# Routing the last expert tile's down weights and the final-stage broadcast rows through different staging buffers

A Trainium2 kernel in raw Bass, reviewed for correctness before it was run.

## The reference

~~~python
import jax, jax.numpy as jnp
from jax import lax
import numpy as np
D_MODEL = 1024
BATCH = 1
SEQ = 128
DEPTH = 1
DEC_BATCH = 1
DEC_SEQ = 512
PAST_LEN = 128
GRID_W = 64
D_RNN = 1024
N_LRU_BLOCKS = 16
LRU_BLOCK = D_RNN // N_LRU_BLOCKS
CONV_W = 4
LRU_C = 8.0
N_HEADS = 16
HEAD_DIM = 64
D_ATT = N_HEADS * HEAD_DIM
WIN_H = 8
WIN_W = 16
Q_BLOCK_W = WIN_W
K_BLOCK_W = 2 * WIN_W
CTX_Q_BLOCK = 128
N_EXPERTS = 16
N_GROUPS = 4
EXPERTS_PER_GROUP = N_EXPERTS // N_GROUPS
TOP_K = 2
D_EXPERT = 512
N_MOD = 6
D_IN = 2 * D_RNN + 3 * D_ATT + 2 * D_MODEL
EPS = 1e-6
NEG_INF = -1e30
kernel_name = 'hybrid_rglru_natten_moe_prefix_step'
def rms_norm(x, g):
    xf = x.astype(jnp.float32)
    y = xf * lax.rsqrt(jnp.mean(xf * xf, axis=-1, keepdims=True) + EPS)
    return (y * g.astype(jnp.float32)).astype(x.dtype)
def modulation(cvec, w_ada, b_ada):
    m = jax.nn.silu(cvec) @ w_ada + b_ada
    m = m.reshape(m.shape[:-1] + (1, N_MOD, D_MODEL))
    return tuple(m[..., i, :] for i in range(N_MOD))
def modulate(x, g, shift, scale):
    return rms_norm(x, g) * (1 + scale) + shift
def in_projection(h, w_in):
    p = h @ w_in
    b, t = p.shape[:2]
    x_rnn, gate_rnn, q, k, v, gates = jnp.split(
        p, [D_RNN, 2 * D_RNN, 2 * D_RNN + D_ATT, 2 * D_RNN + 2 * D_ATT, 2 * D_RNN + 3 * D_ATT], axis=-1)
    heads = lambda z: z.reshape(b, t, N_HEADS, HEAD_DIM)
    return x_rnn, gate_rnn, heads(q), heads(k), heads(v), gates
def conv_centred(u, w, b):
    t = u.shape[1]
    up = jnp.pad(u, ((0, 0), (CONV_W // 2, CONV_W - 1 - CONV_W // 2), (0, 0)))
    y = b
    for j in range(CONV_W):
        y = y + up[:, j:j + t] * w[j]
    return y
def _linear_combine(e1, e2):
    a1, b1 = e1
    a2, b2 = e2
    return a1 * a2, a2 * b1 + b2
def lru_direction(u, w_a, b_a, w_x, b_x, lam, h0, reverse):
    if reverse:
        u = jnp.flip(u, axis=1)
    b, t, _ = u.shape
    ub = u.reshape(b, t, N_LRU_BLOCKS, LRU_BLOCK)
    r = jax.nn.sigmoid(jnp.einsum('btnc,ncd->btnd', ub, w_a).reshape(b, t, D_RNN) + b_a)
    i = jax.nn.sigmoid(jnp.einsum('btnc,ncd->btnd', ub, w_x).reshape(b, t, D_RNN) + b_x)
    log_a = -LRU_C * jax.nn.softplus(-lam.astype(jnp.float32)) * r.astype(jnp.float32)
    a = jnp.exp(log_a)
    inp = jnp.sqrt(-jnp.expm1(2.0 * log_a)) * (i * u).astype(jnp.float32)
    inp = inp.at[:, 0].add(a[:, 0] * h0.astype(jnp.float32))
    _, h = lax.associative_scan(_linear_combine, (a, inp), axis=1)
    h_final = h[:, -1]
    if reverse:
        h = jnp.flip(h, axis=1)
    return h.astype(u.dtype), h_final.astype(u.dtype)
def rglru_branch(x_rnn, gate_rnn, h0, conv_w, conv_b, lru_wa, lru_ba, lru_wx, lru_bx, lru_lam):
    u = conv_centred(x_rnn, conv_w, conv_b)
    h_f, fin_f = lru_direction(u, lru_wa[0], lru_ba[0], lru_wx[0], lru_bx[0], lru_lam[0], h0[:, 0], False)
    h_b, fin_b = lru_direction(u, lru_wa[1], lru_ba[1], lru_wx[1], lru_bx[1], lru_lam[1], h0[:, 1], True)
    y = (h_f + h_b) * jax.nn.gelu(gate_rnn)
    return y, jnp.stack([fin_f, fin_b], axis=1)
def context_attention(q, k, v):
    b, p_len, h, hd = q.shape
    n_qb = p_len // CTX_Q_BLOCK
    qb = jnp.moveaxis((q * HEAD_DIM ** -0.5).reshape(b, n_qb, CTX_Q_BLOCK, h, hd), 1, 0)
    def block(qi):
        s = jnp.einsum('bqhd,bkhd->bhqk', qi, k).astype(jnp.float32)
        p = jax.nn.softmax(s, axis=-1).astype(v.dtype)
        return jnp.einsum('bhqk,bkhd->bqhd', p, v)
    o = lax.map(block, qb)
    return jnp.moveaxis(o, 0, 1).reshape(b, p_len, h * hd)
def neighbourhood_attention(q, k, v, k_ctx, v_ctx, rpb):
    b, t, h, hd = q.shape
    rows = t // GRID_W
    kh = min(WIN_H, rows)
    n_cb = GRID_W // Q_BLOCK_W
    n_keys = kh * K_BLOCK_W
    cb = jnp.arange(n_cb)
    key_cols = jnp.clip(cb * Q_BLOCK_W - WIN_W // 2, 0, GRID_W - K_BLOCK_W)[:, None] + jnp.arange(K_BLOCK_W)
    q_cols = cb[:, None] * Q_BLOCK_W + jnp.arange(Q_BLOCK_W)
    q_start = jnp.clip(q_cols - WIN_W // 2, 0, GRID_W - WIN_W)
    kc = key_cols[:, None, :]
    col_valid = (kc >= q_start[..., None]) & (kc < q_start[..., None] + WIN_W)
    dc_idx = jnp.clip(kc - q_cols[..., None] + WIN_W - 1, 0, 2 * WIN_W - 2)
    mask = jnp.broadcast_to(col_valid[:, None, :, None, :],
                            (n_cb, 1, Q_BLOCK_W, kh, K_BLOCK_W)).reshape(n_cb, 1, Q_BLOCK_W, n_keys)
    k_grid = k.reshape(b, rows, GRID_W, h, hd)
    v_grid = v.reshape(b, rows, GRID_W, h, hd)
    q_rows = jnp.moveaxis((q * HEAD_DIM ** -0.5).reshape(b, rows, GRID_W, h, hd), 1, 0)
    def row_block(args):
        r, q_row = args
        start = jnp.clip(r - kh // 2, 0, rows - kh)
        dr_idx = start + jnp.arange(kh) - r + WIN_H - 1
        bias = rpb[:, dr_idx[None, None, :, None], dc_idx[:, :, None, :]]
        bias = jnp.transpose(bias, (1, 0, 2, 3, 4)).reshape(n_cb, h, Q_BLOCK_W, n_keys)
        def gather(grid):
            sl = lax.dynamic_slice_in_dim(grid, start, kh, axis=1)
            blk = sl[:, :, key_cols]
            return jnp.transpose(blk, (0, 2, 1, 3, 4, 5)).reshape(b, n_cb, n_keys, h, hd)
        k_blk = gather(k_grid)
        v_blk = gather(v_grid)
        qb = q_row.reshape(b, n_cb, Q_BLOCK_W, h, hd)
        s_lat = jnp.einsum('bcqhd,bckhd->bchqk', qb, k_blk).astype(jnp.float32) + bias.astype(jnp.float32)
        s_lat = jnp.where(mask, s_lat, NEG_INF)
        s_ctx = jnp.einsum('bcqhd,bphd->bchqp', qb, k_ctx).astype(jnp.float32)
        p = jax.nn.softmax(jnp.concatenate([s_lat, s_ctx], axis=-1), axis=-1).astype(v.dtype)
        o = (jnp.einsum('bchqk,bckhd->bcqhd', p[..., :n_keys], v_blk)
             + jnp.einsum('bchqp,bphd->bcqhd', p[..., n_keys:], v_ctx))
        return o.reshape(b, GRID_W, h, hd)
    out = lax.map(row_block, (jnp.arange(rows), q_rows))
    return jnp.moveaxis(out, 0, 1).reshape(b, t, h * hd)
def merge_branches(y_rnn, y_att, gates, w_br_rnn, w_br_att, w_out):
    g_rnn, g_att = jnp.split(jax.nn.sigmoid(gates), 2, axis=-1)
    return (g_rnn * (y_rnn @ w_br_rnn) + g_att * (y_att @ w_br_att)) @ w_out
def moe_ffn(h, w_router, router_bias, w_exp_gate, w_exp_up, w_exp_down):
    shape = h.shape
    t = h.reshape(-1, D_MODEL)
    n = t.shape[0]
    scores = jax.nn.sigmoid((t @ w_router).astype(jnp.float32))
    sel = (scores + router_bias.astype(jnp.float32)).reshape(n, N_GROUPS, EXPERTS_PER_GROUP)
    group_score = lax.top_k(sel, TOP_K)[0].sum(-1)
    best_group = jnp.argmax(group_score, axis=-1)
    in_group = (best_group[:, None] == jnp.arange(N_GROUPS))[..., None]
    masked = jnp.where(in_group, sel, NEG_INF).reshape(n, N_EXPERTS)
    _, idx = lax.top_k(masked, TOP_K)
    w = jnp.take_along_axis(scores, idx, axis=-1)
    w = w / jnp.sum(w, axis=-1, keepdims=True)
    combine = jnp.sum(jax.nn.one_hot(idx, N_EXPERTS, dtype=jnp.float32) * w[..., None], axis=1).astype(h.dtype)
    y = jnp.zeros_like(t)
    for e in range(N_EXPERTS):
        a = jax.nn.silu(t @ w_exp_gate[e]) * (t @ w_exp_up[e])
        y = y + combine[:, e:e + 1] * (a @ w_exp_down[e])
    return y.reshape(shape)
def trunk_layer(x, cvec, ctx_k, ctx_v, h0, w_ada, b_ada, norm_g, w_in, conv_w, conv_b, lru_wa, lru_ba, lru_wx,
                lru_bx, lru_lam, rpb, w_br_rnn, w_br_att, w_out, w_router, router_bias, w_exp_gate, w_exp_up,
                w_exp_down):
    sh1, sc1, g1, sh2, sc2, g2 = modulation(cvec, w_ada, b_ada)
    h = modulate(x, norm_g[0], sh1, sc1)
    x_rnn, gate_rnn, q, k, v, gates = in_projection(h, w_in)
    if h0 is None:
        h0 = jnp.zeros((x.shape[0], 2, D_RNN), x.dtype)
    y_rnn, h_fin = rglru_branch(x_rnn, gate_rnn, h0, conv_w, conv_b, lru_wa, lru_ba, lru_wx, lru_bx, lru_lam)
    if ctx_k is None:
        y_att = context_attention(q, k, v)
        ctx_k, ctx_v = k, v
    else:
        y_att = neighbourhood_attention(q, k, v, ctx_k, ctx_v, rpb)
    x = x + g1 * merge_branches(y_rnn, y_att, gates, w_br_rnn, w_br_att, w_out)
    h = modulate(x, norm_g[1], sh2, sc2)
    x = x + g2 * moe_ffn(h, w_router, router_bias, w_exp_gate, w_exp_up, w_exp_down)
    return x, ctx_k, ctx_v, h_fin
def setup_inputs(seed: int = 0) -> dict:
    key = jax.random.key(seed)
    ks = jax.random.split(key, 28)
    nrm = lambda k, shape, s: jax.random.normal(k, shape, jnp.float32) * s
    a0 = jax.random.uniform(ks[13], (DEPTH, 2, D_RNN), jnp.float32, 0.9, 0.999)
    return {
        'x_prompt': nrm(ks[0], (BATCH, SEQ, D_MODEL), 1.0),
        'x_sample': nrm(ks[1], (DEC_BATCH, DEC_SEQ, D_MODEL), 1.0),
        'cache_k': nrm(ks[2], (DEC_BATCH, DEPTH, PAST_LEN, N_HEADS, HEAD_DIM), 1.0),
        'cache_v': nrm(ks[3], (DEC_BATCH, DEPTH, PAST_LEN, N_HEADS, HEAD_DIM), 1.0),
        'state_lru': nrm(ks[4], (DEC_BATCH, DEPTH, 2, D_RNN), 0.5),
        'c': nrm(ks[5], (DEC_BATCH, D_MODEL), 1.0),
        'c_ctx': nrm(ks[6], (D_MODEL,), 1.0),
        'w_ada': nrm(ks[7], (DEPTH, D_MODEL, N_MOD * D_MODEL), 0.5 * D_MODEL ** -0.5),
        'b_ada': nrm(ks[8], (DEPTH, N_MOD * D_MODEL), 0.02),
        'norm_g': 1.0 + nrm(ks[9], (DEPTH, 2, D_MODEL), 0.1),
        'w_in': nrm(ks[10], (DEPTH, D_MODEL, D_IN), D_MODEL ** -0.5),
        'conv_w': nrm(ks[11], (DEPTH, CONV_W, D_RNN), CONV_W ** -0.5),
        'conv_b': nrm(ks[12], (DEPTH, D_RNN), 0.02),
        'lru_wa': nrm(ks[14], (DEPTH, 2, N_LRU_BLOCKS, LRU_BLOCK, LRU_BLOCK), LRU_BLOCK ** -0.5),
        'lru_ba': nrm(ks[15], (DEPTH, 2, D_RNN), 0.1),
        'lru_wx': nrm(ks[16], (DEPTH, 2, N_LRU_BLOCKS, LRU_BLOCK, LRU_BLOCK), LRU_BLOCK ** -0.5),
        'lru_bx': nrm(ks[17], (DEPTH, 2, D_RNN), 0.1),
        'lru_lam': jnp.log(a0) - jnp.log1p(-a0),
        'rpb': nrm(ks[18], (DEPTH, N_HEADS, 2 * WIN_H - 1, 2 * WIN_W - 1), 0.1),
        'w_br_rnn': nrm(ks[19], (DEPTH, D_RNN, D_MODEL), D_RNN ** -0.5),
        'w_br_att': nrm(ks[20], (DEPTH, D_ATT, D_MODEL), D_ATT ** -0.5),
        'w_out': nrm(ks[21], (DEPTH, D_MODEL, D_MODEL), D_MODEL ** -0.5),
        'w_router': nrm(ks[22], (D_MODEL, N_EXPERTS), D_MODEL ** -0.5),
        'router_bias': nrm(ks[23], (N_EXPERTS,), 0.01),
        'w_exp_gate': nrm(ks[24], (DEPTH, N_EXPERTS, D_MODEL, D_EXPERT), D_MODEL ** -0.5),
        'w_exp_up': nrm(ks[25], (DEPTH, N_EXPERTS, D_MODEL, D_EXPERT), D_MODEL ** -0.5),
        'w_exp_down': nrm(ks[26], (DEPTH, N_EXPERTS, D_EXPERT, D_MODEL), D_EXPERT ** -0.5),
        'final_norm_g': 1.0 + nrm(ks[27], (D_MODEL,), 0.1),
    }
def reference(x_prompt, x_sample, cache_k, cache_v, state_lru, c, c_ctx, w_ada, b_ada, norm_g, w_in, conv_w,
              conv_b, lru_wa, lru_ba, lru_wx, lru_bx, lru_lam, rpb, w_br_rnn, w_br_att, w_out, w_router,
              router_bias, w_exp_gate, w_exp_up, w_exp_down, final_norm_g):
    xp = x_prompt
    xs = x_sample
    ks, vs, hs = [], [], []
    for l in range(DEPTH):
        xp, k_l, v_l, h_l = trunk_layer(
            xp, c_ctx, None, None, None, w_ada[l], b_ada[l], norm_g[l], w_in[l], conv_w[l], conv_b[l],
            lru_wa[l], lru_ba[l], lru_wx[l], lru_bx[l], lru_lam[l], rpb[l], w_br_rnn[l], w_br_att[l], w_out[l],
            w_router, router_bias, w_exp_gate[l], w_exp_up[l], w_exp_down[l])
        ks.append(k_l)
        vs.append(v_l)
        hs.append(h_l)
        xs, _, _, _ = trunk_layer(
            xs, c, cache_k[:, l], cache_v[:, l], state_lru[:, l], w_ada[l], b_ada[l], norm_g[l], w_in[l],
            conv_w[l], conv_b[l], lru_wa[l], lru_ba[l], lru_wx[l], lru_bx[l], lru_lam[l], rpb[l], w_br_rnn[l],
            w_br_att[l], w_out[l], w_router, router_bias, w_exp_gate[l], w_exp_up[l], w_exp_down[l])
    y_prompt = rms_norm(xp, final_norm_g)
    y_sample = rms_norm(xs, final_norm_g)
    new_cache_k = jnp.stack(ks, axis=1)
    new_cache_v = jnp.stack(vs, axis=1)
    new_state_lru = jnp.stack(hs, axis=1)
    return (y_prompt, y_sample, new_cache_k, new_cache_v, new_state_lru)
_drawn_inputs = setup_inputs
def setup_inputs(seed=0):
    import zlib
    import numpy as np
    out = dict(_drawn_inputs(seed))
    spreads = {}
    factors = {'state_lru': 3.473, 'lru_ba': 2.921, 'rpb': 5.263}
    for name, (base, spread) in spreads.items():
        noise = np.random.default_rng([zlib.crc32(name.encode()), seed]).standard_normal(out[name].shape)
        drawn = base * np.exp(spread * noise) if base else spread * noise
        out[name] = __import__('jax').numpy.asarray(drawn.astype(out[name].dtype))
    for name, factor in factors.items():
        out[name] = (out[name] * factor).astype(out[name].dtype)
    return out
~~~

## The kernel before

This version passed the check below.

Parts that the change does not touch are left out, as marked.

~~~python
from contextlib import ExitStack
import numpy as np
import concourse.bass as bass
from concourse import mybir
F32 = mybir.dt.float32
F32R = mybir.dt.float32r
I32 = mybir.dt.int32
ALU = mybir.AluOpType
ACT = mybir.ActivationFunctionType
AX = mybir.AxisListType.X
P = 128
D = 1024
KT = D // P
NP = 128
NL = 512
T = NP + NL
TT = T // P
HALF = T // 2
GRID_W, ROWS = 64, NL // 64
GC = 8
NG = GRID_W // GC
HEADS, HD = 16, 64
WIN = 16
EPS = 1e-6
NEG = -1e30
LAT = NP + 3
TW = LAT + NL + 1
XPW = TW + 3
BLOCKS = 5
KEY0 = [0, 64, 192, 256]
WTYPE = [0, 1, 1, 2]
WOFF = [16, 8, 0]
VTILE = [(1, 3), (2, 4), (4, 6), (5, 7)]
N1, N2, N3 = 5 * KT, 4 * KT, KT
SCRATCH = 4096
E, TOPK, SP_G = 16, 2, 4
FE = 512
SPILL = ((TOPK * T - 1) // P + 1) // 2 * 2
NT = E + SPILL
GATES_END = N1 + N2 - 4
ADA = 256
ADA0 = 2 * D // ADA
ADW = 512
NADW = 4 * D // ADW
PACK = 4 * P + 2 * P
def consts():
# ... lines 47 to 49 left out
    c["iota128"] = np.tile(np.arange(P), (P, 1))
    c["prio4"] = np.tile(np.arange(4, 0, -1), (P, 1))
    c["prio16"] = np.tile(np.arange(16, 0, -1), (P, 1))
    c["iota16"] = np.tile(np.arange(16), (P, 1))
    c["iotaT"] = np.tile(np.arange(NT), (P, 1))
# ... lines 55 to 66 left out
    for k, v in c.items():
        at[k] = (sum(x.shape[1] for x in cols), v.shape[1])
        cols.append(v)
    return at, np.concatenate(cols, 1).astype(np.float32), m.reshape(P, 3 * 256).astype(np.float32)
CAT, CARR, CMASK = consts()
NPAR = 16
def build(nc, xT, cT, w_ada, w_ada_late, b_ada, norm_g, final_g, wtiles, par_in, pack, rpb, w_router, r_bias,
          experts, cst_in, mask_in, y_out, k_out, v_out, state_out):
    ctx = ExitStack()
    def region(start):
# ... lines 77 to 85 left out
    def sem(name):
        return ctx.enter_context(nc.semaphore(name))
# ... lines 88 to 145 left out
    for i in range(2):
        for held, name in ((qHi, "qHi"), (qLo, "qLo"), (kHi, "kHi"), (kLo, "kLo")):
            held.append(p1(f"{name}{i}", [T], F32R))
        if i == 0:
            gone_end = p1.at[0]
    bias = p1("bias", [ROWS, 2, 48])
    s0 = region(y0)
    ada0 = [s0(f"ada0_{i}", [KT, ADA]) for i in range(ADA0)]
    xin = s0("xin", [KT, T])
    sqx = [s0(f"sqx{i}", [T]) for i in range(2)]
    hn = [s0(f"hn{i}", [T]) for i in range(2)]
    assert s0.at[0] <= late
    srg = region(gone)
    rg = [srg(f"rg{i}", [HEADS, 48]) for i in range(2)]
    p2 = region(keep.at[0])
    yrHi, yrLo = p2("yrHi", [KT, T], F32R), p2("yrLo", [KT, T], F32R)
    assert p2.at[0] <= early
    yaHi, yaLo = p2("yaHi", [KT, T], F32R), p2("yaLo", [KT, T], F32R)
    assert p2.at[0] <= gone
    p2.at[0] = gone
    tg = [p2(f"tg{i}", [T]) for i in range(4)]
    assert p2.at[0] <= gone_end
    ms = p2("ms", [T])
    adaL = [p2(f"adaL{i}", [2, ADW]) for i in range(2)]
    xres = region(h0)("xres", [KT, T])
    pm = region(y0)
    mHi, mLo = pm("mHi", [KT, T], F32R), pm("mLo", [KT, T], F32R)
    p3 = region(h0)
    h2T = p3("h2T", [KT, T])
    hrow = p3("hrow", [TT, D])
    Wraw = [p3(f"W{n}", [KT, FE]) for n in "gud"]
    gb_at = p3.at[0]
    W_hi, W_lo = [p3("WgHi", [KT, FE], F32R)], [p3("WgLo", [KT, FE], F32R)]
    W_hi.append(p3("WuHi", [KT, FE], F32R))
    W_lo.append(p3("WuLo", [KT, FE], F32R))
    x1t_at = p3.at[0]
    x1t = p3("x1t", [TT, D])
    x1 = region(p3.at[0])("x1", [KT, T])
    hS_at = p3.at[0]
    hS = [p3(f"hS{i}", [D]) for i in range(2)]
    hSH = [p3(f"hSH{i}", [KT, P], F32R) for i in range(2)]
    hSL = [p3(f"hSL{i}", [KT, P], F32R) for i in range(2)]
    aS = p3("aS", [FE])
    tS = p3("tS", [FE])
    aTH, aTL = p3("aTH", [FE // P, P], F32R), p3("aTL", [FE // P, P], F32R)
    pd = region(h0)
    W_hi.append(pd("WdHi", [KT, FE], F32R))
    W_lo.append(pd("WdLo", [KT, FE], F32R))
    Ys = [pd(f"Ys{i}", [D]) for i in range(2)]
    pb = region(gb_at)
    g2b = pb("g2b", [2, D])
    fgb = pb("fgb", [D])
    p5 = region(p3.at[0])
    sc = p5("sc", [TT, E])
    sel = p5("sel", [TT, E])
    rt = [p5(f"rt{i}", [TT, E]) for i in range(4)]
    q20 = [p5(f"q20_{i}", [TT, SP_G]) for i in range(6)]
# ... lines 203 to 228 left out
    PS = ctx.enter_context(nc.psum_tensor("PS", [P, 8, 512], F32))
# ... lines 230 to 266 left out
    hs_in = [sem(f"hs_in{i}") for i in range(2)]
    W_in, W_hi_ok, W_lo_ok = ([sem(f"W{n}_{x}") for n in "gud"] for x in ("in", "hi_ok", "lo_ok"))
    Wd_loP = sem("Wd_loP")
    ht_mm, ht_hi, ht_lo, at_hi = sem("ht_mm"), sem("ht_hi"), sem("ht_lo"), sem("at_hi")
    g_mm, u_mm, at_mm, d_mm = sem("g_mm"), sem("u_mm"), sem("at_mm"), sem("d_mm")
    W_mm = [g_mm, u_mm, d_mm]
    th_ok, a_ok, at_lo, ys_evA, ys_evD = sem("th_ok"), sem("a_ok"), sem("at_lo"), sem("ys_evA"), sem("ys_evD")
    ys_out = [sem(f"ys_out{i}") for i in range(2)]
# ... lines 275 to 277 left out
    done, st_out = [sem(f"done{i}") for i in range(2)], sem("st_out")
    ticks = sem("ticks")
    dve_seq, act_seq, pool_seq = sem("dve_seq"), sem("act_seq"), sem("pool_seq")
    h2d = nc.dram_tensor("h2_rows", (T, D), F32, kind="Internal").ap()
    yd = nc.dram_tensor("slot_rows", (NT * P, D), F32, kind="Internal").ap()
    biasd = nc.dram_tensor("bias_rows", (KT, P, ROWS * 96), F32, kind="Internal").ap()
    g2d = nc.dram_tensor("g2_rows", (2 * KT, P), F32, kind="Internal").ap()
# ... lines 285 to 332 left out
    def _(sp):
# ... lines 334 to 354 left out
        def iteration(m, q, project):
            i = 2 * m + q
            for c in range(5 if project else 4):
                n = 5 * i + c
                sp.wait_ge(w_lo, n + 1)
                sp.dma_start(wRaw[(q + c) % 2][:], wtiles[bass.ds(n + 2, 1)].rearrange("o p k c -> (o p) k c")) \
                    .then_inc(raw_in[(q + c) % 2], 16)
                if project:
# ... lines 363 to 368 left out
                    if c == 4:
                        sp.wait_ge(pk_lo, i + 1)
                        sp.dma_start(pk[:], pack[bass.ds(i + 1, 1)].rearrange("o p c -> (o p) c")).then_inc(pk_in, 16)
                    if c == 3:
                        if isinstance(i, int) and i == 0:
                            sp.wait_ge(bias_out, 16 * 16)
                        wait(sp, tab_ok, 3 * i)
                        sp.dma_start(bias[:].rearrange("p r t w -> p (r t w)"),
                                     biasd[bass.ds(i, 1)].rearrange("o p c -> (o p) c")).then_inc(bias_in, 16)
                if c == 2 and not (isinstance(i, int) and i < 1):
                    sp.wait_ge(v_hi, i)
                    sp.wait_ge(k_ok, i)
                    sp.dma_start(v_out[:, bass.ds((i - 1) * P, P)], vout[:]).then_inc(kv_out, 16)
                    sp.dma_start(k_out[:, bass.ds((i - 1) * P, P)], kout[:]).then_inc(kv_out, 16)
        sp.dma_start(pk[:], pack[0]).then_inc(pk_in, 16)
        iterations(nc.sync, iteration)
        def weight(n, b):
            sp.wait_ge(w_lo, n + 1)
            sp.dma_start(wRaw[b][:], wtiles[bass.ds(n + 2, 1)].rearrange("o p k c -> (o p) k c")) \
                .then_inc(raw_in[b], 16)
        def modulation(j, x):
            wait(sp, adaL_used[x % 2], 2 * j + x // 2)
            sp.dma_start(adaL[x % 2][:], w_ada_late[bass.ds(j, 1), :, 2 * x:2 * x + 2].rearrange("o p k c -> (o p) k c")) \
                .then_inc(adaL_in[x % 2], 16)
        def merge(j):
# ... lines 394 to 414 left out
        sp.dma_start(state_out, fin[:]).then_inc(st_out, 16)
        def load(x, t, ex):
            wait(sp, W_lo_ok[x], t)
            if x == 2:
                wait(sp, Wd_loP, t)
            sp.sem_inc(ticks, 1)
            sp.dma_start(Wraw[x][:], experts[bass.ds(ex, 1), x].rearrange("o p (k f) -> (o p) k f", k=KT)) \
                .then_inc(W_in[x], 16)
        sp.wait_ge(half_mm, 2 * (N1 + N2 + N3))
        for x in range(3):
            load(x, 0, 0)
        load(0, 1, 1)
        sp.wait_ge(g2T_ok, 1)
        sp.dma_start(g2d, g2T[0:2 * KT, :]).then_inc(g2_out, 16)
        for t in range(TT):
            sp.wait_ge(tr_ev, 2 * (t + 1))
            sp.dma_start(h2d[t * P:(t + 1) * P, :], hrow[:, t, :]).then_inc(hrow_out, 16)
        for x in (1, 2):
            load(x, 1, 1)
        def rows_out(t, b):
            sp.wait_ge(ys_evA, t + 1)
            sp.wait_ge(ys_evD, t + 1)
            sp.dma_start(yd[bass.ds(t * P, P), :], Ys[b][:]).then_inc(ys_out[b], 16)
        def of_tile(t):
            return sp.value_load(eI[0:1, bass.ds(t, 1)], min_val=0, max_val=E - 1)
        sp.wait_ge(spill_zero, 16 * SPILL)
        more = spill_pairs(sp)
        def step(s, b, expert_of):
            load(0, s + 2, expert_of(s + 2))
            load(1, s + 2, expert_of(s + 2))
            if not (isinstance(s, int) and s == 0):
                load(2, s + 1, expert_of(s + 1))
                rows_out(s - 1, 1 - b)
        step(0, 0, int)
        step(1, 1, int)
        with nc.sync.Fori(0, more + (E // 2 - 2)) as j:
            for b in range(2):
                step(2 * j + 2 + b, b, of_tile)
        load(2, 2 * more + (E - 1), of_tile(2 * more + (E - 1)))
        rows_out(2 * more + (E - 3), 1)
        sp.wait_ge(g_mm, 2 * more + E)
        sp.wait_ge(g2_out, 16)
        for g in range(2):
            sp.dma_start(g2b[:, g, :].rearrange("p (k c) -> p k c", c=P),
                         g2d.rearrange("(k g) c -> g k c", g=2)[g].unsqueeze(0).broadcast_to([P, KT, P])) \
                .then_inc(gb_in, 16)
        sp.dma_start(fgb[:], final_g.broadcast_to([P, D])).then_inc(gb_in, 16)
        rows_out(2 * more + (E - 2), 0)
        rows_out(2 * more + (E - 1), 1)
        for t in range(TT):
            sp.wait_ge(out_ok, t + 1)
            sp.dma_start(y_out[t * P:(t + 1) * P, :], yo[t % 2][:]).then_inc(done[t % 2], 16)
        for b in range(2):
            sp.wait_ge(done[b], 16 * ((TT + 1 - b) // 2))
        sp.wait_ge(st_out, 16)
        sp.wait_ge(kv_out, 32 * KT)
    @block.gpsimd
    def _(pool):
        nc.gpsimd.memset(ones[:], 1.0).then_inc(ones_ok, 1)
        for g in range(2):
            nc.gpsimd.memset(rg[g][:], 0.0).then_inc(rg_zero, 1)
        for hh in range(2):
            for ty in range(3):
                x = nc.gpsimd.memset(tab[:, hh, ty, 256:384], 0.0)
        x.then_inc(tab_zero, 1)
        def low(n, b):
            pool.wait_ge(w_hi, n + 1)
            wait(pool, half_mm, 2 * (n - 1))
            nc.gpsimd.tensor_tensor(wLo[b][:], wRaw[b][:], wHi[b][:].bitcast(F32), ALU.subtract).then_inc(w_lo, 1)
        low(0, 0)
        pool.wait_ge(hl_ok, KT)
# ... lines 486 to 493 left out
        def weights_low(x, part):
            return nc.gpsimd.tensor_tensor(W_lo[x][:, part], Wraw[x][:, part], W_hi[x][:, part].bitcast(F32),
                                           ALU.subtract)
        for x in range(2):
            pool.wait_ge(W_hi_ok[x], 2)
            weights_low(x, slice(0, KT)).then_inc(W_lo_ok[x], 1)
        def down_low(t):
            pool.wait_ge(W_hi_ok[2], 2 * t + 2)
            pool.sem_inc(ticks, 1)
            weights_low(2, slice(KT // 2, KT)).then_inc(Wd_loP, 1)
        down_low(0)
        more = spill_pairs(pool)
        pool.wait_ge(hrow_out, 16 * TT)
        seq = Seq(pool, pool_seq)
        def gather(t, b):
            wait(pool, ht_mm, t - 1)
            seq.step(nc.gpsimd.tensor_copy(idxc[b][:], idxI[:, bass.ds(t, 1)]))
            seq.last()
            pool.sem_inc(ticks, 1)
            nc.gpsimd.indirect_dma_start(out=hS[b][:], out_offset=None, in_=h2d,
                                         in_offset=bass.IndirectOffsetOnAxis(ap=idxc[b][:], axis=0)) \
                .then_inc(hs_in[b], 16)
        gather(0, 0)
        gather(1, 1)
        gather(2, 0)
        gather(3, 1)
        with nc.gpsimd.Fori(0, more + (E // 2 - 2)) as j:
            seq.enter(j, 2)
            for b in range(2):
                down_low(2 * j + 1 + b)
                gather(2 * j + 4 + b, b)
        seq.leave(more + (E // 2 - 2))
        for t in range(E - 3, E):
            down_low(2 * more + t)
        for b in range(2):
            pool.wait_ge(ys_out[b], 16 * more + 8 * E)
        pool.sem_inc(ticks, 1)
        for t in range(TT):
            for x, G in enumerate((G1, G2)):
                nc.gpsimd.indirect_dma_start(out=G[t][:], out_offset=None, in_=yd,
                                             in_offset=bass.IndirectOffsetOnAxis(ap=slotI[:, x, t:t + 1], axis=0)) \
                    .then_inc(gy_in[t], 16)
    @block.tensor
    def _(pe):
        mm = nc.tensor.matmul
        pe.wait_ge(csil_ok, 1)
        def ada(out, w):
            for k in range(KT):
                x = mm(out, csil[:, k, :], w[:, k, :], start=(k == 0), stop=(k == KT - 1))
            return x
        def ada_columns(first, row):
            for t in range(row.shape[1] // P):
                x = mm(PS[:, 7, bass.ds(256 + 2 * first + 2 * t, 2)], row[:, t * P:(t + 1) * P], C("ident")[0:2, 0:2],
                       start=True, stop=True)
            return x
        def sum_squares(sq, k, ok0, bank, b):
            pe.wait_ge(sq_ok, ok0 + k + 1)
# ... lines 551 to 733 left out
                .then_inc(inv_mm, 1)
        def h_cols(t, b, r):
            pe.wait_ge(hs_in[b], r)
            wait(pe, ht_lo, t)
            for k in range(KT):
                x = nc.tensor.transpose(PS[:, k // 4, (k % 4) * P:(k % 4 + 1) * P], hS[b][:, k * P:(k + 1) * P],
                                        C("ident"))
            x.then_inc(ht_mm, 1)
        def product(out, lhs, rhs, n, cols):
            for k in range(n):
                for l, r in ((0, 0), (0, 1), (1, 0)):
                    x = mm(out, lhs[l][:, k, :], rhs[r](k)[:, cols], start=(k == 0 and l == r),
                           stop=(k == n - 1 and l == 1))
            return x
        def up(t, b, x, bank):
            pe.wait_ge(W_lo_ok[x], t + 1)
            return product(PS[:, bank, :], (hSH[b], hSL[b]),
                           (lambda k: W_hi[x][:, k, :], lambda k: W_lo[x][:, k, :]), KT, slice(0, FE))
        def a_cols(t):
            pe.wait_ge(a_ok, t + 1)
            wait(pe, at_lo, t)
            for k in range(FE // P):
                x = nc.tensor.transpose(PS[:, 5, k * P:(k + 1) * P], aS[:, k * P:(k + 1) * P], C("ident"))
            x.then_inc(at_mm, 1)
        def down(t):
            pe.wait_ge(at_lo, t + 1)
            pe.wait_ge(W_lo_ok[2], t + 1)
            pe.wait_ge(Wd_loP, t + 1)
            wait(pe, ys_evA, t)
            wait(pe, ys_evD, t)
            for h in range(2):
                x = product(PS[:, 6 + h, :], (aTH, aTL),
                            (lambda k: W_hi[2][:, 2 * k + h, :], lambda k: W_lo[2][:, 2 * k + h, :]), FE // P,
                            slice(0, FE))
            x.then_inc(d_mm, 1)
        def expert(t, b, r_next=None):
            first = isinstance(t, int) and t == 0
            pe.wait_ge(ht_lo, t + 1)
            wait(pe, a_ok, t - 1)
            up(t, b, 0, 2 + b).then_inc(g_mm, 1)
            if not first:
                a_cols(t - 1)
            wait(pe, a_ok, t)
            up(t, b, 1, 4).then_inc(u_mm, 1)
            if r_next is not None:
                h_cols(t + 1, 1 - b, r_next)
            if not first:
                down(t - 1)
        more = spill_pairs(pe)
        h_cols(0, 0, 16)
        expert(0, 0, 16)
        expert(1, 1, 32)
        with nc.tensor.Fori(0, more + (E // 2 - 2)) as j:
            expert(2 * j + 2, 0, 16 * (j + 2))
            expert(2 * j + 3, 1, 16 * (j + 3))
        expert(2 * more + (E - 2), 0, 16 * more + 8 * E)
        expert(2 * more + (E - 1), 1)
        a_cols(2 * more + (E - 1))
        down(2 * more + (E - 1))
    @block.scalar
    def _(act):
        A = nc.scalar.activation
        seq = Seq(act, act_seq)
        act.wait_ge(cvec_in, 16)
        A(ctan[:], cvec[:], ACT.Tanh, scale=0.5).then_inc(par_e, 1)
        act.wait_ge(par_ok, 1)
        A(pt2[:], pt1[:], ACT.Exp, scale=-1.0).then_inc(par_e, 1)
        act.wait_ge(x_in, 16)
        def squares(src, sq, k, n0, b):
            if not isinstance(k, int) or k >= 2:
                act.wait_ge(ss_mm, n0 + k - 1)
            A(sq[b][:], src, ACT.Square).then_inc(sq_ok, 1)
        for k in range(KT):
            squares(xin[:, k, :], sqx, k, 0, k % 2)
        def high(n, b):
            act.wait_ge(raw_in[b], 16 * r_of(n, b))
            wait(act, half_mm, 2 * (n - 1))
            A(wHi[b][:], wRaw[b][:], ACT.Copy).then_inc(w_hi, 1)
        cur = [0]
        def r_of(n, b):
            return n // 2 + 1 if isinstance(n, int) else cur[0]
        act.wait_ge(ms_ok, 1)
        A(rstd[:], rstd[:], ACT.Sqrt).then_inc(rt_ok, 1)
# ... lines 817 to 826 left out
        def iteration(m, q, project):
            i = 2 * m + q
            first = isinstance(i, int) and i == 0
            for s in range(10 if project else 15):
                for hh, lag in ((0, 4), (1, 5)):
                    f = attention(i, s, lag, q)
                    if f:
# ... lines 834 to 838 left out
                        A(PtHi[:, 0:nt, hh * P:(hh + 1) * P], PS[:, 6, 0:nt * P].rearrange("p (t q) -> p t q", q=P),
                          ACT.Copy).then_inc(pt_hi, 1)
                if s % 2 == 0 and (project or s < 8):
                    c = s // 2
# ... lines 843 to 845 left out
                if f:
                    a, blk, b, pair = f
                    act.wait_ge(pv_mm, a + 1)
                    for hh, hd in enumerate(heads):
                        A(ya[hd, bass.ds(pair, 1), blk * P:(blk + 1) * P].rearrange("p o c -> p (o c)"),
                          PS[hd, 7, hh * P:(hh + 1) * P], ACT.Copy).then_inc(ya_ok, 1)
                if s == 7 and not first:
                    act.wait_ge(gate_z, i)
# ... lines 854 to 872 left out
                if s == 0 and project:
# ... lines 874 to 876 left out
                    wait(act, lru_mm, 4 * i)
                    A(lwHi[:], pk[:, 0:4 * P], ACT.Copy).then_inc(lw_hi, 1)
                if s == 5 and project:
                    wait(act, pv_mm, BLOCKS * (i - 1))
                    A(cHi[q][:], pk[:, 4 * P:PACK], ACT.Copy).then_inc(pk_hi, 1)
                if s == 3 and not first:
                    act.wait_ge(kt_mm, i)
                    wait(act, kv_out, 32 * (i - 1))
                    A(kout[:], PS[:, 2, 0:P], ACT.Copy).then_inc(k_ok, 1)
                if s == 4 and not first:
                    act.wait_ge(vt_mm, i)
                    wait(act, kv_out, 32 * (i - 1))
                    wait(act, pv_mm, BLOCKS * (i - 1))
                    A(vout[:], PS[:, 2, 0:P], ACT.Copy)
                    A(VHi[:].rearrange("p (b t) c -> p b (t c)", b=2), PS[:, 2:4, :], ACT.Copy).then_inc(v_hi, 1)
                if s == 4 and project:
                    act.wait_ge(u_ok, i + 1)
                    wait(act, lru_mm, 4 * i)
                    A(uHi[:], u[:], ACT.Copy).then_inc(u_hi, 1)
                f = attention(i, s, 1, q)
                if f:
# ... lines 898 to 903 left out
                if project:
# ... lines 905 to 907 left out
                    if c in (0, 4):
# ... lines 909 to 916 left out
                        if h == 0:
                            A(buf[:, o:o + NP], src[:, 0:NP], ACT.Copy, scale=sca)
                            x = A(nat(lat, 0, g_lat), grp(src[:, NP:HALF], 0, g_lat), ACT.Copy, scale=sca)
                        else:
                            x = A(nat(lat, g_lat, NG), grp(src, g_lat, NG), ACT.Copy, scale=sca)
                    else:
                        dst = (None, qHi[q], kHi[q], vT)[c]
# ... lines 924 to 927 left out
                        if h == 0 and c == 2:
                            wait(act, kt_mm, i)
                            A(kraw[:], src[:, 0:P], ACT.Copy)
                        if h == 0 and c == 3:
                            wait(act, vt_mm, i)
                        x = A(dst[:, h * HALF:(h + 1) * HALF], src, ACT.Copy, scale=HD ** -0.5 if c == 1 else 1.0)
                    x.then_inc(half_ev, 1)
                elif s < 8:
# ... lines 936 to 940 left out
                if not project and 8 <= s < 12:
# ... lines 942 to 944 left out
                    for k in (2 * (s - 8), 2 * (s - 8) + 1):
                        A(yrHi[:, k, :], yr[:, k, :], ACT.Copy).then_inc(yhi_ok, 1)
        iterations(nc.scalar, iteration, seq, 8)
        act.wait_ge(yr_ok, KT)
# ... lines 949 to 951 left out
        for k in range(0, KT, 4):
            A(yaHi[:, k:k + 4, :], ya[:, k:k + 4, :], ACT.Copy).then_inc(yhi_ok, 1)
        def merge(j, r, n, n_half, gates=True):
            for c in range(4 if gates else 2):
                cur[0] = n_half + (c + 1) // 2 + 1
                high(n + c + 1, (c + 1) % 2)
                for h in range(2):
                    cols = slice(h * HALF, (h + 1) * HALF)
                    if c == 1:
                        act.wait_ge(sum_ok, 2 * j + h + 1)
                        A(mHi[:, bass.ds(j, 1), cols].rearrange("p o c -> p (o c)"), ms[:, cols], ACT.Copy, scale=0.5) \
                            .then_inc(mhi_ok, 1)
                    if c >= 2:
# ... lines 965 to 976 left out
        def project(j):
            for b in range(2):
# ... lines 979 to 982 left out
                if not (isinstance(k, int) and k < 0):
                    act.wait_ge(x1_ok, 2 * k + 2)
                    squares(x1[:, bass.ds(k, 1), :].rearrange("p o c -> p (o c)"), sq1, k, KT, 1 - b)
        project(0)
        with nc.scalar.Fori(1, KT // 2 - 1) as j:
# ... lines 988 to 991 left out
        def weights_high(x, t):
            act.wait_ge(W_in[x], 16 * (t + 1))
            wait(act, W_mm[x], t)
            for k in range(0, KT, 4):
                A(W_hi[x][:, k:k + 4], Wraw[x][:, k:k + 4], ACT.Copy).then_inc(W_hi_ok[x], 1)
        act.wait_ge(ms_ok, 2)
        A(rstd[:], rstd[:], ACT.Sqrt).then_inc(rt_ok, 1)
# ... lines 999 to 1006 left out
        for half in range(2):
            for gi in range(2 * TT):
                g, o = 2 * TT * half + gi, gi % 2 * 512
                act.wait_ge(tr_mm, g + 1)
                dst = (hrow if half == 0 else x1t)[:, gi // 2, o:o + 512]
                A(dst, PS[:, 4 + g % 4, :], ACT.Copy).then_inc(tr_ev, 1)
        def h_high(t, b):
            act.wait_ge(ht_mm, t + 1)
            wait(act, u_mm, t - 1)
            A(hSH[b][:], PS[:, 0:2, :].rearrange("p h (k c) -> p (h k) c", k=4), ACT.Copy).then_inc(ht_hi, 1)
        def expert(t, b, ro, last=False, rows_only=False):
            before = not (isinstance(t, int) and t == 0)
            if not rows_only:
                act.wait_ge(g_mm, t + 1)
                wait(act, a_ok, t)
                A(tS[:], PS[:, 2 + b, :], ACT.Tanh, scale=0.5).then_inc(th_ok, 1)
            if before:
                act.wait_ge(at_mm, t)
                wait(act, d_mm, t - 1)
                A(aTH[:], PS[:, 5, :].rearrange("p (k c) -> p k c", k=4), ACT.Copy, scale=0.5).then_inc(at_hi, 1)
            if not last:
                weights_high(0, t + 1)
                h_high(t + 1, 1 - b)
                weights_high(1, t + 1)
            if before:
                act.wait_ge(d_mm, t)
                wait(act, ys_out[1 - b], ro)
                A(Ys[1 - b][:, 0:512], PS[:, 6, :], ACT.Copy).then_inc(ys_evA, 1)
                if not rows_only:
                    weights_high(2, t)
        act.wait_ge(hrow_out, 16 * TT)
        weights_high(2, 0)
        more = spill_pairs(act)
        h_high(0, 0)
        expert(0, 0, 0)
        expert(1, 1, 0)
        expert(2, 0, 0)
        with nc.scalar.Fori(0, more + (E // 2 - 2)) as j:
            expert(2 * j + 3, 1, 16 * (j + 1))
            expert(2 * j + 4, 0, 16 * (j + 1))
        expert(2 * more + (E - 1), 1, 16 * more + 8 * (E - 2), last=True)
        expert(2 * more + E, 0, 16 * more + 8 * (E - 2), last=True, rows_only=True)
        for t in range(TT + 1):
            if t < TT:
                act.wait_ge(gy_in[t], 32)
                A(G1[t][:], G1[t][:], ACT.Copy, scale=w12[:, 0, t:t + 1]).then_inc(g1_ok, 1)
            if t >= 1:
                o = t - 1
                act.wait_ge(x2_ok, o + 1)
                if o:
                    act.wait_ge(sqo_ok, o)
                seq.step(A(sqo[:], xo[o % 2][:], ACT.Square, accum_out=stat[:, o:o + 1]))
                seq.last()
# ... lines 1060 to 1062 left out
    def _(dve):
# ... lines 1064 to 1128 left out
        for k in range(KT + 1):
# ... lines 1130 to 1136 left out
            if k >= 1:
                dve.wait_ge(hh_ok, k)
                dve.wait_ge(hn_ok, k)
                v.tensor_tensor(hLo[:, k - 1, :], hn[(k - 1) % 2][:], hHi[:, k - 1, :].bitcast(F32), ALU.subtract) \
                    .then_inc(hl_ok, 1)
        def tables(ty):
# ... lines 1143 to 1148 left out
        def iteration(m, q, project):
# ... lines 1150 to 1152 left out
            for s in range(10 if project else 15):
                for hh, lag in ((0, 4), (1, 5)):
                    f = attention(i, s, lag, q)
                    if f:
# ... lines 1157 to 1159 left out
                        v.tensor_tensor(PtLo[:, 0:nt, cols], PS[:, 6, 0:nt * P].rearrange("p (t q) -> p t q", q=P),
                                        PtHi[:, 0:nt, cols].bitcast(F32), ALU.subtract).then_inc(pt_lo, 1)
                f = attention(i, s, 2, q)
                if f:
# ... lines 1164 to 1172 left out
                if f:
# ... lines 1174 to 1176 left out
                    for hh in range(2):
                        w, tb = (P, tab[:, hh, 0, 256:384]) if blk == 0 else (384, tab[:, hh, WTYPE[blk - 1], :])
                        dve.wait_ge(qk_mm, 2 * a + hh + 1)
                        wait(dve, pt_mm, 2 * (a - 2) + hh + 1)
                        dve.sem_inc(ticks, 1)
                        v.tensor_tensor_reduce(out=Sb[(blk + b) % 2][hh][:, 0:w], in0=PS[:, 4 + hh, 0:w], in1=tb,
                                               scale=-1.0, scalar=3e38, op0=ALU.add, op1=ALU.min,
                                               accum_out=nmax[hh][:]).then_inc(score_ok, 1)
                if project and 3 <= s < 7:
# ... lines 1186 to 1188 left out
                    if c == 1:
                        x = v.scalar_tensor_tensor(qLo[q][:, cols], src, HD ** -0.5, qHi[q][:, cols].bitcast(F32),
                                                   ALU.mult, ALU.subtract)
                    else:
                        x = v.tensor_tensor(kLo[q][:, cols], src, kHi[q][:, cols].bitcast(F32), ALU.subtract)
# ... lines 1194 to 1199 left out
                if s == 0 and project:
                    dve.wait_ge(lw_hi, i + 1)
                    v.tensor_tensor(lwLo[:], pk[:, 0:4 * P], lwHi[:].bitcast(F32), ALU.subtract).then_inc(lw_lo, 1)
                if s == 8 and project:
                    dve.wait_ge(pk_hi, i + 1)
# ... lines 1205 to 1260 left out
                if s == 5 and project:
                    dve.wait_ge(u_hi, i + 1)
                    v.tensor_tensor(uLo[:], u[:], uHi[:].bitcast(F32), ALU.subtract).then_inc(u_lo, 1)
                if s in (8, 9) and project:
                    if s == 8:
# ... lines 1266 to 1306 left out
        def merge(j, r, n, gates=True):
# ... lines 1308 to 1330 left out
            for h in range(2):
                cols = slice(h * HALF, (h + 1) * HALF)
                dve.wait_ge(mhi_ok, 2 * j + h + 1)
                v.scalar_tensor_tensor(mLo[:, bass.ds(j, 1), cols].rearrange("p o c -> p (o c)"), ms[:, cols], 0.5,
                                       mHi[:, bass.ds(j, 1), cols].rearrange("p o c -> p (o c)").bitcast(F32),
                                       ALU.mult, ALU.subtract).then_inc(mlo_ok, 1)
            if not (isinstance(j, int) and j in (0, KT - 1)):
                dve.wait_ge(ada_tp, j)
# ... lines 1339 to 1479 left out
        seq.last()
        st(v.tensor_tensor(ovn[:], ove[:], ovn[:], ALU.subtract))
        st(v.tensor_scalar(t0[:], rank[:], P - 0.5, None, ALU.is_gt))
        for x in range(2, TT):
# ... lines 1484 to 1492 left out
        seq.last()
        st(v.tensor_tensor(t3[:], t3[:], e16, ALU.subtract))
        seq.last()
        st(v.tensor_tensor(t3[:], t3[:], t1[:], ALU.mult))
# ... lines 1497 to 1527 left out
        def weights_low(x, t):
            for k in range(0, KT if x < 2 else KT // 2, 4):
                dve.wait_ge(W_hi_ok[x], 2 * t + (k // 4 + 1))
                y = v.tensor_tensor(W_lo[x][:, k:k + 4], Wraw[x][:, k:k + 4], W_hi[x][:, k:k + 4].bitcast(F32),
                                    ALU.subtract)
            y.then_inc(W_lo_ok[x], 1)
        def h_low(t, b):
            dve.wait_ge(ht_hi, t + 1)
            v.tensor_tensor(hSL[b][:], PS[:, 0:2, :].rearrange("p h (k c) -> p (h k) c", k=4),
                            hSH[b][:].bitcast(F32), ALU.subtract).then_inc(ht_lo, 1)
        def expert(t, b, ro, last=False, rows_only=False):
            before = not (isinstance(t, int) and t == 0)
            if not rows_only:
                dve.wait_ge(th_ok, t + 1)
                st(v.scalar_tensor_tensor(tS[:], tS[:], 1.0, PS[:, 2 + b, :], ALU.add, ALU.mult))
            if before:
                dve.wait_ge(at_hi, t)
                v.scalar_tensor_tensor(aTL[:], PS[:, 5, :].rearrange("p (k c) -> p k c", k=4), 0.5,
                                       aTH[:].bitcast(F32), ALU.mult, ALU.subtract).then_inc(at_lo, 1)
            if not last:
                weights_low(0, t + 1)
            if not rows_only:
                dve.wait_ge(u_mm, t + 1)
                wait(dve, at_mm, t)
                seq.last()
                v.tensor_tensor(aS[:], tS[:], PS[:, 4, :], ALU.mult).then_inc(a_ok, 1)
            if not last:
                h_low(t + 1, 1 - b)
                weights_low(1, t + 1)
            if before:
                dve.wait_ge(d_mm, t)
                wait(dve, ys_out[1 - b], ro)
                v.tensor_copy(Ys[1 - b][:, 512:1024], PS[:, 7, :]).then_inc(ys_evD, 1)
                if not rows_only:
                    weights_low(2, t)
        more = spill_pairs(dve)
        weights_low(2, 0)
        h_low(0, 0)
        expert(0, 0, 0)
        expert(1, 1, 0)
        expert(2, 0, 0)
        with nc.vector.Fori(0, more + (E // 2 - 2)) as j:
            seq.enter(j, 2)
            expert(2 * j + 3, 1, 16 * (j + 1))
            expert(2 * j + 4, 0, 16 * (j + 1))
        seq.leave(more + (E // 2 - 2))
        expert(2 * more + (E - 1), 1, 16 * more + 8 * (E - 2), last=True)
        expert(2 * more + E, 0, 16 * more + 8 * (E - 2), last=True, rows_only=True)
        dve.wait_ge(gb_in, 48)
        for t in range(TT + 1):
            if t < TT:
                b = t % 2
                dve.wait_ge(gy_in[t], 32)
                dve.wait_ge(g1_ok, t + 1)
                if t >= 2:
                    dve.wait_ge(out_ok, t - 1)
                st(v.scalar_tensor_tensor(xo[b][:], G2[t][:], w12[:, 1, t:t + 1], G1[t][:], ALU.mult, ALU.add))
                seq.last()
# ... lines 1586 to 1598 left out
_OUTS = [("y", (T, D)), ("k", (NP, D)), ("v", (NP, D)), ("state", (P, KT, 2))]
def kernel(**a):
# ... lines 1601 to 1636 left out
    pack[0:KT, :, 5 * P:] = arr("cache_v")[0, 0].reshape(P, KT, P).transpose(1, 0, 2)
    ex = np.stack([arr("w_exp_gate")[0].reshape(E, KT, P, FE).transpose(0, 2, 1, 3).reshape(E, P, KT * FE),
                   arr("w_exp_up")[0].reshape(E, KT, P, FE).transpose(0, 2, 1, 3).reshape(E, P, KT * FE),
                   arr("w_exp_down")[0].reshape(E, FE // P, P, D).transpose(0, 2, 1, 3).reshape(E, P, KT * FE)], 1)
    ins = {
        "xT": columns(x).transpose(0, 2, 1),
# ... lines 1643 to 1653 left out
        "r_bias": arr("router_bias")[None, :],
        "experts": ex,
        "cst_in": CARR,
        "mask_in": CMASK.reshape(P, 3, 256),
# ... lines 1658 to 1660 left out
    for name, v in ins.items():
        v = np.ascontiguousarray(v)
        arrays[f"in_{name}"] = v
        args.append(nc.dram_tensor(f"in_{name}", v.shape, mybir.dt.from_np(v.dtype), kind="ExternalInput").ap())
    for name, shape in _OUTS:
        args.append(nc.dram_tensor(f"out_{name}", shape, F32, kind="ExternalOutput").ap())
# ... lines 1667 to 1673 left out
~~~

## The change

The end of the expert loop is shortened. The down weights of the last tile are loaded into the gate staging buffer `Wraw[0]`, which is free once the last gate split is done, and are split into `W_hi[0]`/`W_lo[0]` after the last gate product. The raw down buffer therefore retires one tile early, so `g2b` and `fgb` now lie over it and can be fetched before the last products finish. GpSimd drops its share of the last split, and the Vector engine does all eight blocks.

~~~diff
--- before.py
+++ after.py
@@ -172,10 +172,11 @@
     mHi, mLo = pm("mHi", [KT, T], F32R), pm("mLo", [KT, T], F32R)
     p3 = region(h0)
     h2T = p3("h2T", [KT, T])
     hrow = p3("hrow", [TT, D])
-    Wraw = [p3(f"W{n}", [KT, FE]) for n in "gud"]
+    Wraw = [p3(f"W{n}", [KT, FE]) for n in "gu"]
     gb_at = p3.at[0]
+    Wraw.append(p3("Wd", [KT, FE]))
     W_hi, W_lo = [p3("WgHi", [KT, FE], F32R)], [p3("WgLo", [KT, FE], F32R)]
     W_hi.append(p3("WuHi", [KT, FE], F32R))
     W_lo.append(p3("WuLo", [KT, FE], F32R))
     x1t_at = p3.at[0]
@@ -449,11 +450,15 @@
         step(1, 1, int)
         with nc.sync.Fori(0, more + (E // 2 - 2)) as j:
             for b in range(2):
                 step(2 * j + 2 + b, b, of_tile)
-        load(2, 2 * more + (E - 1), of_tile(2 * more + (E - 1)))
+        sp.wait_ge(W_lo_ok[0], 2 * more + E)
+        sp.sem_inc(ticks, 1)
+        sp.dma_start(Wraw[0][:], experts[bass.ds(of_tile(2 * more + (E - 1)), 1), 2]
+                     .rearrange("o p (k f) -> (o p) k f", k=KT)).then_inc(W_in[2], 16)
         rows_out(2 * more + (E - 3), 1)
-        sp.wait_ge(g_mm, 2 * more + E)
+        sp.wait_ge(W_lo_ok[2], 2 * more + (E - 1))
+        sp.wait_ge(Wd_loP, 2 * more + (E - 1))
         sp.wait_ge(g2_out, 16)
         for g in range(2):
             sp.dma_start(g2b[:, g, :].rearrange("p (k c) -> p k c", c=P),
                          g2d.rearrange("(k g) c -> g k c", g=2)[g].unsqueeze(0).broadcast_to([P, KT, P])) \
@@ -522,9 +527,9 @@
             for b in range(2):
                 down_low(2 * j + 1 + b)
                 gather(2 * j + 4 + b, b)
         seq.leave(more + (E // 2 - 2))
-        for t in range(E - 3, E):
+        for t in range(E - 3, E - 1):
             down_low(2 * more + t)
         for b in range(2):
             pool.wait_ge(ys_out[b], 16 * more + 8 * E)
         pool.sem_inc(ticks, 1)
@@ -754,17 +759,18 @@
             wait(pe, at_lo, t)
             for k in range(FE // P):
                 x = nc.tensor.transpose(PS[:, 5, k * P:(k + 1) * P], aS[:, k * P:(k + 1) * P], C("ident"))
             x.then_inc(at_mm, 1)
-        def down(t):
+        def down(t, m=2):
             pe.wait_ge(at_lo, t + 1)
             pe.wait_ge(W_lo_ok[2], t + 1)
-            pe.wait_ge(Wd_loP, t + 1)
+            if m == 2:
+                pe.wait_ge(Wd_loP, t + 1)
             wait(pe, ys_evA, t)
             wait(pe, ys_evD, t)
             for h in range(2):
                 x = product(PS[:, 6 + h, :], (aTH, aTL),
-                            (lambda k: W_hi[2][:, 2 * k + h, :], lambda k: W_lo[2][:, 2 * k + h, :]), FE // P,
+                            (lambda k: W_hi[m][:, 2 * k + h, :], lambda k: W_lo[m][:, 2 * k + h, :]), FE // P,
                             slice(0, FE))
             x.then_inc(d_mm, 1)
         def expert(t, b, r_next=None):
             first = isinstance(t, int) and t == 0
@@ -788,9 +794,9 @@
             expert(2 * j + 3, 1, 16 * (j + 3))
         expert(2 * more + (E - 2), 0, 16 * more + 8 * E)
         expert(2 * more + (E - 1), 1)
         a_cols(2 * more + (E - 1))
-        down(2 * more + (E - 1))
+        down(2 * more + (E - 1), 0)
     @block.scalar
     def _(act):
         A = nc.scalar.activation
         seq = Seq(act, act_seq)
@@ -1027,13 +1033,18 @@
             if not last:
                 weights_high(0, t + 1)
                 h_high(t + 1, 1 - b)
                 weights_high(1, t + 1)
+            if last and not rows_only:
+                act.wait_ge(W_in[2], 16 * (t + 1))
+                act.wait_ge(g_mm, t + 1)
+                for k in range(0, KT, 4):
+                    A(W_hi[0][:, k:k + 4], Wraw[0][:, k:k + 4], ACT.Copy).then_inc(W_hi_ok[2], 1)
             if before:
                 act.wait_ge(d_mm, t)
                 wait(act, ys_out[1 - b], ro)
                 A(Ys[1 - b][:, 0:512], PS[:, 6, :], ACT.Copy).then_inc(ys_evA, 1)
-                if not rows_only:
+                if not last:
                     weights_high(2, t)
         act.wait_ge(hrow_out, 16 * TT)
         weights_high(2, 0)
         more = spill_pairs(act)
@@ -1553,13 +1564,19 @@
                 v.tensor_tensor(aS[:], tS[:], PS[:, 4, :], ALU.mult).then_inc(a_ok, 1)
             if not last:
                 h_low(t + 1, 1 - b)
                 weights_low(1, t + 1)
+            if last and not rows_only:
+                for k in range(0, KT, 4):
+                    dve.wait_ge(W_hi_ok[2], 2 * t + (k // 4 + 1))
+                    y = v.tensor_tensor(W_lo[0][:, k:k + 4], Wraw[0][:, k:k + 4], W_hi[0][:, k:k + 4].bitcast(F32),
+                                        ALU.subtract)
+                y.then_inc(W_lo_ok[2], 1)
             if before:
                 dve.wait_ge(d_mm, t)
                 wait(dve, ys_out[1 - b], ro)
                 v.tensor_copy(Ys[1 - b][:, 512:1024], PS[:, 7, :]).then_inc(ys_evD, 1)
-                if not rows_only:
+                if not last:
                     weights_low(2, t)
         more = spill_pairs(dve)
         weights_low(2, 0)
         h_low(0, 0)
~~~

## The check

The check is the build for the chip, then a run in the instruction-level simulator with its race detector on. The run must end, and the outputs must be finite and agree with the reference within bounds. The ways it can end:

A. it passes
B. a data race: two accesses to the same memory (SBUF, PSUM or DRAM) that nothing orders, a PSUM bank conflict among them
C. a semaphore race: a wait that different increments can meet, or an increment or clear that is not ordered with a wait and can change what the wait sees
D. deadlock or hang: instructions wait on each other for ever, whether the build finds the cycle, the simulator stops, or the run times out
E. NaN or inf turns up in an output or on the way
F. wrong values: finite, but they differ from the reference by more than the check allows
G. a read of memory that was never written or still holds another tile's data, or an access out of bounds
H. the build refuses the kernel: no space, an operand or instruction that the hardware rules do not allow, or a check of the builder such as low-precision accumulation
I. the chip stops the program with an error

## The review, before the run

Let N = 2*more + E be the number of expert tiles, numbered 0 to N-1.

**Least trusted: `W_in[2]`, now shared by two loads that may be in flight together.** In the loop's last trip, s = N-3, SP issues `load(2, s + 1, ...)`. Call it load A: tile N-2 into `Wraw[2]`, raising `W_in[2]` from 16(N-2) to 16(N-1). After `rows_out(N-4)`, SP issues the new load B into `Wraw[0]`, also `.then_inc(W_in[2], 16)`.

The old last load waited for `W_lo_ok[2]` and `Wd_loP` to reach N-1. Both follow the split of tile N-2, so A had been consumed. B instead waits for `sp.wait_ge(W_lo_ok[0], 2 * more + E)`.

- That value comes from the Vector engine's `weights_low(0, t + 1)` inside `expert(N-2)`. It follows ScalarE's `weights_high(0, N-1)` in the same trip.
- ScalarE first waits for A in `weights_high(2, t)`, at the end of `expert(N-2)`. That is after `weights_high(0, ...)`, `h_high`, `weights_high(1, ...)` and the `d_mm` wait.
- The Vector engine's last witness of down weights before that increment is tile N-3.
- `rows_out(N-4)` proves only the output of tile N-4.

Nothing makes A complete before B is issued. ScalarE's `act.wait_ge(W_in[x], 16 * (t + 1))` with t = N-2 needs 16(N-1), and increments from either load can supply it, for example 8 from A and 8 from B. ScalarE would then copy a `Wraw[2]` that still partly holds tile N-3.

Issuing both from SP does not help. The Trainium skill's DMA page says completion is not FIFO per issuing engine, and that two DMAs in flight sharing one semaphore can satisfy a wait early. Elsewhere the kernel gives each in-flight slot its own semaphore (`raw_in`, `hs_in`, `ys_out`, `done`) or waits for the full sum (`gb_in` 48). Only this load breaks that rule. The likely report is a semaphore race on `W_in[2]`.

**`Wraw[0]` reuse.** The last readers are ScalarE's high copy and then the Vector split, which raises `W_lo_ok[0]` to N. B waits for N. Safe.

**`W_hi[0]`/`W_lo[0]` reuse.** ScalarE waits for `g_mm` at N, so the last gate product has finished. The Vector engine follows through `W_hi_ok[2]`. Safe.

**Counts.**
- `W_hi_ok[2]` reaches 2(N-1) from tiles 0 to N-2, then gains 2. The waits are 2(N-1)+1 and 2(N-1)+2.
- `W_lo_ok[2]` reaches N-1, then N. `down(N-1, 0)` waits for N.
- `Wd_loP`: one before the loop, tiles 1 to N-4 in it, N-3 and N-2 after it, giving N-1. `down(N-2)` and SP want N-1, and the last `down` skips it. These all agree.

**`g2b`/`fgb` over `Wraw[2]`.** They need 12 KiB of 16 KiB. SP waits until both halves of tile N-2 are split. The old `g_mm` wait belonged to the old address. The total region size is unchanged. Any later buffers that start after `fgb` are filled only after the `ys_out` or `gy_in` waits. Safe as far as shown.

**Hang.** B depends only on Vector work in `expert(N-2)`. `down(N-2)` does not need B. ScalarE and Vector wait for B in `expert(N-1)` before draining tile N-2, but PE can finish `down(N-2)` meanwhile. SP issues B before `rows_out(N-3)`. No cycle.

**Layout and numerics.** B uses the same view `[..., 2]` and the same `k f` layout. `down(..., 0)` indexes `2 * k + h` as before. The Vector engine covers all of KT, including the half that was GpSimd's. PSUM banks 6 and 7 keep their order.

Chances: A 16%, B 7%, C 70%, D 2%, E 1%, F 2%, G 1%, H 1%, I 0%.

Forecast: C.

## The result

The version failed with a semaphore race.

~~~text
SemaphoreRace: Activation (I-6725) waits for semaphore $214 Wd_in >= 272, which can be met by SP (I-820) (incremented it to 272) and also by SP (I-861) (incremented it to 288): on hardware the wait may pass after either.
~~~

## The repair

A later version passed the same check. Against the failing version:

~~~diff
--- before.py
+++ after.py
@@ -265,18 +265,19 @@
                                                sem("gb_in"))
     lg_in, lg_act, ohs_ok, rk_mm, oh_ok, inv_mm, idx_ok = (sem("lg_in"), sem("lg_act"), sem("ohs_ok"), sem("rk_mm"),
                                                            sem("oh_ok"), sem("inv_mm"), sem("idx_ok"))
     hs_in = [sem(f"hs_in{i}") for i in range(2)]
     W_in, W_hi_ok, W_lo_ok = ([sem(f"W{n}_{x}") for n in "gud"] for x in ("in", "hi_ok", "lo_ok"))
     Wd_loP = sem("Wd_loP")
     ht_mm, ht_hi, ht_lo, at_hi = sem("ht_mm"), sem("ht_hi"), sem("ht_lo"), sem("at_hi")
     g_mm, u_mm, at_mm, d_mm = sem("g_mm"), sem("u_mm"), sem("at_mm"), sem("d_mm")
     W_mm = [g_mm, u_mm, d_mm]
+    Wl_in = sem("Wl_in")
     th_ok, a_ok, at_lo, ys_evA, ys_evD = sem("th_ok"), sem("a_ok"), sem("at_lo"), sem("ys_evA"), sem("ys_evD")
     ys_out = [sem(f"ys_out{i}") for i in range(2)]
     gy_in = [sem(f"gy_in{i}") for i in range(TT)]
     x2_ok, sso_ok, vo_ok, sqo_ok, out_ok = sem("x2_ok"), sem("sso_ok"), sem("vo_ok"), sem("sqo_ok"), sem("out_ok")
     g1_ok = sem("g1_ok")
     done, st_out = [sem(f"done{i}") for i in range(2)], sem("st_out")
     ticks = sem("ticks")
     dve_seq, act_seq, pool_seq = sem("dve_seq"), sem("act_seq"), sem("pool_seq")
     h2d = nc.dram_tensor("h2_rows", (T, D), F32, kind="Internal").ap()
@@ -448,19 +449,19 @@
                 rows_out(s - 1, 1 - b)
         step(0, 0, int)
         step(1, 1, int)
         with nc.sync.Fori(0, more + (E // 2 - 2)) as j:
             for b in range(2):
                 step(2 * j + 2 + b, b, of_tile)
         sp.wait_ge(W_lo_ok[0], 2 * more + E)
         sp.sem_inc(ticks, 1)
         sp.dma_start(Wraw[0][:], experts[bass.ds(of_tile(2 * more + (E - 1)), 1), 2]
-                     .rearrange("o p (k f) -> (o p) k f", k=KT)).then_inc(W_in[2], 16)
+                     .rearrange("o p (k f) -> (o p) k f", k=KT)).then_inc(Wl_in, 16)
         rows_out(2 * more + (E - 3), 1)
         sp.wait_ge(W_lo_ok[2], 2 * more + (E - 1))
         sp.wait_ge(Wd_loP, 2 * more + (E - 1))
         sp.wait_ge(g2_out, 16)
         for g in range(2):
             sp.dma_start(g2b[:, g, :].rearrange("p (k c) -> p k c", c=P),
                          g2d.rearrange("(k g) c -> g k c", g=2)[g].unsqueeze(0).broadcast_to([P, KT, P])) \
                 .then_inc(gb_in, 16)
         sp.dma_start(fgb[:], final_g.broadcast_to([P, D])).then_inc(gb_in, 16)
@@ -1029,19 +1030,19 @@
             if before:
                 act.wait_ge(at_mm, t)
                 wait(act, d_mm, t - 1)
                 A(aTH[:], PS[:, 5, :].rearrange("p (k c) -> p k c", k=4), ACT.Copy, scale=0.5).then_inc(at_hi, 1)
             if not last:
                 weights_high(0, t + 1)
                 h_high(t + 1, 1 - b)
                 weights_high(1, t + 1)
             if last and not rows_only:
-                act.wait_ge(W_in[2], 16 * (t + 1))
+                act.wait_ge(Wl_in, 16)
                 act.wait_ge(g_mm, t + 1)
                 for k in range(0, KT, 4):
                     A(W_hi[0][:, k:k + 4], Wraw[0][:, k:k + 4], ACT.Copy).then_inc(W_hi_ok[2], 1)
             if before:
                 act.wait_ge(d_mm, t)
                 wait(act, ys_out[1 - b], ro)
                 A(Ys[1 - b][:, 0:512], PS[:, 6, :], ACT.Copy).then_inc(ys_evA, 1)
                 if not last:
                     weights_high(2, t)
~~~

## Which parts matter

Each of these was run through the same check:

- only the part of the repair at lines 274 to 274 (from `th_ok, a_ok, at_lo, ys_evA, ys_evD = sem("th_ok"), sem("a_ok"), sem("a`) of the failing version: failed with a semaphore race, as before
- the repair without its part at lines 457 to 457 (from `.rearrange("o p (k f) -> (o p) k f", k=KT)).then_inc(W_in[2], 16)`) of the failing version: failed with a semaphore race, as before
- the repair without its part at lines 1038 to 1038 (from `act.wait_ge(W_in[2], 16 * (t + 1))`) of the failing version: deadlocked ("DeadlockException: Deadlock detected! / simulate(): machine quiescent with 6 timeline(s) still parked — deadlock: /   core 0 I-1091: parked on SemWait { wait: SyncWait { sync_type: semaphore, id: 236, ant_name: Some("ys_out0"), wait_mode: sem_ge_reg, wait_value: None, wait_reg: Some("Pool_tmp_1087") }, receive_overhead_ns: 8 }")

## Why

**The fault.** Two loads that may be in flight together raise one semaphore.

- Load A is the down load of the next-to-last tile. It is issued inside SP's loop by `load(2, s + 1, expert_of(s + 1))` into `Wraw[2]`.
- Load B is the new down load of the last tile into `Wraw[0]`. It also ends in `.then_inc(W_in[2], 16)`.

**The numbers.** The semaphore `Wd_in` is `W_in[2]`. The wait for 272 is 16*17, so `act.wait_ge(W_in[x], 16 * (t + 1))` stands there with t = 16. The increment to 288 is the eighteenth load. The tile count N = 2*more + E is even. N = 18, with more = 1, fits both numbers, so tile 16 is the next-to-last and tile 17 the last.

Counting down loads gives the same picture. Tiles 0 and 1 come before the steps. Each step with s >= 1 then loads tile s + 1, up to s = 15, which loads tile 16 and brings the count to 272. B brings it to 288.

**Why nothing orders them.** Between A and B, SP waits in `rows_out` for the output of tile 14, which says nothing of tile 16, and then in `sp.wait_ge(W_lo_ok[0], 2 * more + E)`. The Vector engine raises that semaphore to 18 in `expert(16)`, at `weights_low(0, t + 1)`. At that point it depends on ScalarE's `weights_high(0, t + 1)` in the same `expert(16)`.

ScalarE reaches `weights_high(2, t)`, which waits for A, only at the end of that body. So B can be issued, and can increment, before ScalarE has passed its wait for 272. That is the tool's statement: the wait can be met by I-820, which raised the value to 272, and by I-861, which raised it to 288. The identification of I-861 with B follows from the value, not from a printed listing.

The removed line `load(2, 2 * more + (E - 1), of_tile(2 * more + (E - 1)))` waited for `W_lo_ok[2]` and `Wd_loP` to reach N-1. Both follow the split of tile 16, so A had been consumed. The change dropped this order because B goes to another buffer, but kept the old semaphore.

**The repair.** It declares `Wl_in`, raises it from B, and replaces the new wait with `act.wait_ge(Wl_in, 16)`. Now `W_in[2]` has at most one load in flight, since each `load(2, t, ...)` waits for `W_lo_ok[2]` and `Wd_loP`. `Wl_in` has exactly one. This cures the fault, because each wait now names one load.

The runs show how the parts depend on each other.

- The declaration alone leaves the race.
- Without the change to B's increment, the race stays.
- Without the change to the wait, the program deadlocks. `W_in[2]` stops at 272 while ScalarE's `act.wait_ge(W_in[2], 16 * (t + 1))` in `expert(17)` wants 288.

In ScalarE's code that wait comes before the copy into `Ys` that raises `ys_evA` to 17. SP's `rows_out` of tile 16 waits for that value, so `ys_out[0]` never reaches 144. GpSimd's `pool.wait_ge(ys_out[b], 16 * more + 8 * E)` is the printed parked wait on `ys_out0`. The other five parked timelines are not printed, so the rest of this chain is read from the code.

**Not involved.** The placement of `g2b` and `fgb`, the shorter `down_low` tail, the parameter `m` in `down`, and the splits into `W_hi[0]` and `W_lo[0]` stay unchanged in the version that passed.

Moving B behind waits for `W_lo_ok[2]` and `Wd_loP` at N-1 should also restore the order, at the cost of issuing B later (not run).

## On a chip

It could do harm: the Trainium skill's page "DMA: Bandwidth & Descriptors" says each participating DMA engine adds its own +1, and that two DMAs in flight sharing one semaphore can satisfy a wait before the earlier one has landed. ScalarE could then copy a `Wraw[2]` that still partly holds the previous tile's weights, and the outputs could be wrong without an error. How often the timing would allow it is not shown.

## The review in hindsight

The review was right in both cause and letter. The deciding step was to compare B's new guard with the old load's guards and ask what each one proves: "Nothing makes A complete before B is issued." It traced `W_lo_ok[0]` back to the middle of `expert(N-2)` and saw that ScalarE's wait for A stands at the end of that same body. It also named the exact wait that the tool reported, 16(N-1) at t = N-2, which is 272 with N = 18.

Checking that the counts still summed correctly would not have been enough. The final wait for 16N is the full sum and is met only once all N loads, A and B among them, have finished. The exposed wait is the earlier one, which the change did not touch. No flaw in the review bears on the result.

## What to carry to other kernels

When a DMA moves to another buffer and its guard is replaced, check whether the old guard also kept two loads on one semaphore apart. For every wait below the final total, ask whether a later increment can be issued before that wait has passed; matching totals do not answer this. Give each load that may be in flight at the same time its own semaphore, or wait only for the full sum, and change the increment and its wait together, since changing only one left the race or caused a deadlock here.
